# A change to a kernel

A Trainium2 kernel in raw Bass. Each change is traced through the code before it is run; then its result is given, and at the end why.

## The inputs

From the reference program:

~~~python
D_MODEL = 1024
BATCH = 1
SEQ = 256
DEPTH = 1
CHUNK = 64
N_MIXERS = 3
PLE_DIM = 256
D_FF = 4 * D_MODEL
NORM_EPS = 1e-6
SSM_GROUP = 16
SSM_GROUPS = D_MODEL // SSM_GROUP
SSM_STATE = 64
DT_MIN = 1e-3
DT_MAX = 1e-1
CONV_WIDTH = 3
FOX_HEAD_DIM = 64
FOX_HEADS = D_MODEL // FOX_HEAD_DIM
Q_BLOCK = 128
N_SSM_LAYERS = len(range(0, DEPTH, N_MIXERS))
N_CONV_LAYERS = len(range(1, DEPTH, N_MIXERS))
N_FOX_LAYERS = len(range(2, DEPTH, N_MIXERS))
DEPTH_2 = 2
GRID_W = 64
CTX_LEN = 256
HEAD_DIM = 64
BRANCH_WIDTH = D_MODEL // 2
FOURIER_GROUP_DIM = 64
FOURIER_GROUPS = BRANCH_WIDTH // FOURIER_GROUP_DIM
CONV_WIDTH_2 = BRANCH_WIDTH
CONV_KERNEL = 31
GQA_Q_HEADS = BRANCH_WIDTH // HEAD_DIM
GQA_GROUP = 4
GQA_KV_HEADS = GQA_Q_HEADS // GQA_GROUP
DIFF_QK_DIM = HEAD_DIM
DIFF_V_DIM = 2 * HEAD_DIM
DIFF_HEADS = BRANCH_WIDTH // DIFF_V_DIM
N_BRANCH = 4
FFN_HIDDEN = -(-8 * D_MODEL // (3 * 256)) * 256
ROPE_BASE = 10000.0
AXIS_ROT_DIM = HEAD_DIM // 2
EPS = 1e-6
def setup_inputs(seed=0):
    out = dict(first_inputs(seed))
    for name, value in second_inputs(seed + 1).items():
        if name != "x":
            out[name + "_2"] = value
    return out
def setup_inputs(seed=0):
    import zlib
    import numpy as np
    out = dict(_drawn_inputs(seed))
    spreads = {}
    factors = {'norm_ple': 8.0,
     'ssm_lam_re': 8.0,
     'ssm_lam_im': 2.874,
     'ssm_log_dt': 2.889,
     'ssm_b_re': 3.976,
     'ssm_b_im': 3.963,
     'ssm_c_re': 4.088,
     'ssm_c_im': 3.996,
     'norm_mix_2': 8.0,
     'conv_b_2': 8.0,
     'conv_ln_g_2': 8.0,
     'conv_ln_b_2': 8.0,
     'q_norm_2': 8.0,
     'k_norm_2': 8.0,
     'lam_q1_2': 4.267,
     'lam_k1_2': 3.067,
     'lam_q2_2': 3.862,
     'lam_k2_2': 5.504,
     'diff_norm_2': 8.0,
     'norm_ffn_2': 6.947,
     'final_norm_2': 2.908}
    for name, (base, spread) in spreads.items():
        noise = np.random.default_rng([zlib.crc32(name.encode()), seed]).standard_normal(out[name].shape)
        drawn = base * np.exp(spread * noise) if base else spread * noise
        out[name] = __import__('jax').numpy.asarray(drawn.astype(out[name].dtype))
    for name, factor in factors.items():
        out[name] = (out[name] * factor).astype(out[name].dtype)
    return out
~~~

## The kernel

This version passes the check below. Parts that the changes do not touch are left out, as marked.

~~~python
from contextlib import ExitStack
import numpy as np
import concourse.bass as bass
from concourse import mybir
F32 = mybir.dt.float32
F32R = mybir.dt.float32r
I32 = mybir.dt.int32
ALU = mybir.AluOpType
ACT = mybir.ActivationFunctionType
AX_X = mybir.AxisListType.X
P = 128
D = 1024
KD = D // P
SEQ = 256
CTX = 256
# ... lines 16 to 18 left out
GROUPS, GH, STATE = 64, 16, 64
CH = 8
NCH = SEQ // CH
PAIRS = GROUPS // 2
LAYERS = 2
BW = 512
TAPS = 31
# ... lines 26 to 30 left out
V_NMIX2, V_NFFN2, V_FIN2, V_CB, V_LG, V_LB, V_C, V_CC, V_DN = 384, 400, 416, 424, 432, 440, 448, 456, 464
C_ID, C_DFT, C_DIM, C_ROPE, C_EYE, C_SEL, C_END = 0, 128, 640, 896, 1024, 1040, 1072
C_REP, C_CHK, C_ALL = 1072, 1200, 1216
REP, CHK = 128, 256
# ... lines 35 to 61 left out
        self.eng, self.sem, self.n = eng, sem, 0
    def add(self, ins):
        ins.then_inc(self.sem, 1)
        self.n += 1
        return ins
    def value(self):
        return self.n
    def wait(self):
        self.eng.wait_ge(self.sem, self.value())
# ... lines 71 to 75 left out
def build(nc, A, out, spill):
    ctx = ExitStack()
    with ctx:
        base = [nc.sbuf_base]
        def at(name, shape, dt=F32, offset=None):
# ... lines 81 to 89 left out
        def sb(name, shape, dt=F32):
            return at(name, shape, dt)[0]
        def sem(name):
            return ctx.enter_context(nc.semaphore(name))
        const = sb("const", [P, C_END])
        ones = sb("ones", [P, P])
        vecs = sb("vecs", [P, 480])
# ... lines 97 to 104 left out
        xh = sb("xh", [P, KD, SEQ + CTX], F32R)
        xl = sb("xl", [P, KD, SEQ + CTX], F32R)
# ... lines 107 to 110 left out
        ident = const[:, C_ID:C_ID + P]
        gb = ctx.enter_context(nc.psum_tensor("gb", [P, 4, 512], F32))
        mb = ctx.enter_context(nc.psum_tensor("mb", [P, 4, 512], F32))
# ... lines 114 to 128 left out
        F = part_b("F", [P, 2, 8, 2, CH, GH])
        V = part_b("V", [P, NCH, 2, PAIRS])
        w1 = part_b("w1", [P, 4, 2, P])
# ... lines 132 to 134 left out
        gl = at("gl", [P, KD, 512], F32, offset=arena0)[0][:, :, 256:512].rearrange("p (s k) t -> p s k t", s=2)
        part_c = area(arena0 + 32768 + 8192, arena0 + 32768 + 16384)
        aP = part_c("aP", [P, CH + 1, 2, PAIRS])
        sq = part_c("sq", [P, D])
        tE = sq
        ss = part_c("ss", [P, 4, 2])
        chk = part_c("chk", [P, 2, GH])
        fac = part_c("fac", [P, NCH])
        sine = part_c("sine", [P, 1])
        part_w = area(arena0 + 32768 + 16384, arena0 + 65536)
        Bb = part_w("Bb", [P, 2, PAIRS, GH])
        Ct = part_w("Ct", [P, 2, PAIRS, 2 * GH])
        pw = part_w("pw", [P, CH + 1, 2, PAIRS])
        aS = part_w("aS", [P, 2, 2, PAIRS])
        part_d = area(arena1, end)
        E = part_d("E", [P, PAIRS, 2, CH, GH])
        toep_at = part_d.mark[0]
        toep = part_d("toep", [P, CH, GROUPS, GH])
        Fg = [F[:, 0], F[:, 1], F2, E[:, 24:32]]
# ... lines 154 to 158 left out
        U = part_d("U", [P, GROUPS, NCH])
        gain = at("gain", [P, PAIRS, GH], F32, offset=u_at)[0]
        s_at = part_d.mark[0]
        S = part_d("S", [P, NCH, 2, PAIRS])
        Bn = at("Bn", [P, 2, PAIRS, GH], F32, offset=s_at)[0]
        zeros = at("zeros", [P, GROUPS, GH], F32, offset=s_at + 4096)[0]
        Db = x[0:GH, 0:4, SEQ:SEQ + 256].rearrange("p k (g h) -> p k g h", h=GH)
        Dg = x[0:GH, 4:8, SEQ:SEQ + 256].rearrange("p k (g h) -> p k g h", h=GH)
        KT = at("KT", [P, 4, 2, 256], F32, offset=arena0)[0]
        part_d.mark[0] = (end - 3008) // 32 * 32
        sc = part_d("sc", [P, KD, 62])
# ... lines 170 to 248 left out
        s_small = sem("selectors_loaded")
        s_tab = sem("tables_loaded")
        s_pw = sem("powers_ready")
        s_aP = sem("chunk_powers_ready")
# ... lines 253 to 260 left out
        s_vc = sem("vectors_copied")
        s_Ctc = sem("c_copied")
        s_lc = sem("lambda_copied")
        s_th = sem("silu_tanh_ready")
        s_chk = sem("rstd_by_chunk_ready")
        s_fp5 = sem("factors_multiplied")
        s_fac = sem("factors_copied")
        s_F0 = sem("F_row_zero_copied")
        s_h32 = [sem(f"x_by_chunk_loaded{j}") for j in range(CH // 2)]
# ... lines 270 to 272 left out
        s_ac = sem("ada_group_copied")
# ... lines 274 to 286 left out
        s_sc = sem("silu_c_ready")
        s_F = sem("F_ready")
        s_w1t = sem("F_transposed")
        s_w1 = sem("w1_copied")
        s_w1u = sem("w1_used")
        s_E = sem("E_ready")
        s_ss = sem("squares_summed")
        s_U = sem("U_transposed")
        s_Uc = sem("U_copied")
        s_Vc = sem("V_copied")
        s_sk = sem("skip_ready")
        s_S = sem("states_ready")
        s_K = sem("K_multiplied")
        s_Kc = sem("K_copied")
# ... lines 301 to 307 stand in the diff
        s_yw = sem("gelu_argument")
        s_yt = sem("gelu_tanh")
        s_yg = sem("gelu_ready")
        s_xh = sem("operand_hi")
# ... lines 312 to 382 left out
        s_vz = sem("vectors_cleared")
# ... lines 384 to 396 left out
        glu = A["ssm_w_glu"][0]
# ... lines 398 to 404 left out
        p_glu = phase("glu", 8, 4, lambda it, j: cols(glu, it * 512 + (j // 2) * 256 + (0 if j % 2 else D)),
# ... lines 406 to 462 left out
        GROUPS_ADA = ((0, 12), (12, 24), (24, 40), (40, 48))
        FIRST_ADA = GROUPS_ADA[0][1]
# ... lines 465 to 486 left out
        def home(n, T):
            o = HOME.get(n, 0) if T == SEQ else 0
            return slice(o, o + T)
# ... lines 490 to 497 left out
            r = rawv(p.g[it * p.body + j] % RING, p.kts[j], p.cols)
            return r[:, :, h * P:h * P + P] if p.cols == 256 else r[:, h * kt:(h + 1) * kt, :]
        def split_half(t, p, j, h):
            kt, n = half_shape(p, j)
# ... lines 502 to 508 stand in the diff
        def load(sp, g):
            if g == 0:
                sp.wait_ge(s_U, 1)
            if g >= RING:
                last = RINGSEQ[g - RING]
                if last[0] == "ada":
                    sp.wait_ge(ada_used, last[1] + 1)
                else:
                    sp.wait_ge(w_ready, 2 * (last[1].m0 + last[2] + 1))
            now = RINGSEQ[g]
            if now[0] == "ada":
                l, b = divmod(now[1], ADA)
                sp.dma_start(rawv(g % RING, KD), cols(wada[l], b * 256)).then_inc(landed[g % RING], 16)
            else:
                p, (it, j) = now[1], divmod(now[2], now[1].body)
                if in_two(g):
                    for e, src in enumerate(p.halves(it, j)):
                        sp.dma_start(rawv(g % RING, p.kts[j], p.cols)[64 * e:64 * e + 64], src)\
# ... lines 527 to 537 stand in the diff
        for g in range(len(RINGSEQ)):
            landed_by.append((landed_by[g - RING] if g >= RING else 0) + (32 if in_two(g) else 16))
        def ring_landed(eng, g):
# ... lines 541 to 543 left out
        ada_acc = [gb[:, 3, 0:256], mb[:, 2, 0:256], mb[:, 3, 0:256], mb[:, 2, 0:256]]
        ada_out = [gb[:, 3, 256:320], mb[:, 2, 256:320], mb[:, 3, 256:320], mb[:, 2, 320:384]]
        def ada_block(pe, n):
            i, (n0, n1) = next((i, g) for i, g in enumerate(GROUPS_ADA) if g[0] <= n < g[1])
            ring_landed(pe, ada_g[n])
            if n == n0 and i == 3:
                pe.wait_ge(s_mod, 2)
            W, b, o = rawv(ada_g[n] % RING, KD), n - n0, ada_acc[i]
            for k in range(KD):
                c = 32 * (k % 4)
                ins = nc.tensor.matmul(o[c:c + 32, :], sc[:, k, 30 - 2 * b:62 - 2 * b], W[:, k, :],
                                       start=(b == 0 and k < 4), stop=(n == n1 - 1 and k >= 4))
            ins.then_inc(ada_used, 1)
        def ada_copy(act, i):
            act.wait_ge(ada_used, GROUPS_ADA[i][1])
            act.wait_ge(s_at, i)
            nc.scalar.copy(adat[:, :], ada_acc[i]).then_inc(s_ac, 1)
        def ada_select(pe, i):
            pe.wait_ge(s_ac, i + 1)
            for b in range(2):
# ... lines 564 to 569 stand in the diff
            a, h = FINAL[n]
            eng.wait_ge(s_on2, n + 1)
            hs = slice(512 * h, 512 * h + 512)
            eng.dma_start(out[0, a * P:(a + 1) * P, hs], onat[:, a, hs]).then_inc(s_out, 16)
        @block.sync
        def _(sp):
            sp.dma_start(const[:, 0:C_DFT], A["consts"][:, 0:C_DFT]).then_inc(s_const, 16)
# ... lines 577 to 585 left out
            sp.dma_start(lnat[:, 0, :], A["ssm_lam_re"][0].rearrange("(q g) p -> q (g p)", g=2)).then_inc(s_lnat, 16)
            sp.wait_ge(s_lnat, 16 * 3)
            xc = A["x"][0].rearrange("(c j) d -> j c d", j=CH)
            for ri, name in enumerate(("ssm_b_re", "ssm_b_im")):
                bn = A[name][0].rearrange("(q g) p h -> (g p) q h", g=2)
                for r in range(2):
                    sp.dma_start(Bn[:, ri, 16 * r:16 * r + 16, :], bn[:, 16 * r:16 * r + 16, :]).then_inc(s_Bn, 16)
            rowg = A["norm_mix"][0].rearrange("(q g h) -> g q h", g=2, h=GH)
            for g in range(2):
                sp.dma_start(gain[64 * g:64 * g + 64, :, :], rowg[g].partition_broadcast(64)).then_inc(s_Bn, 16)
            for j in range(CH):
                sp.dma_start(h32[:, CH - 1 - j, :], xc[j]).then_inc(s_h32[j // 2], 16)
            sp.dma_start(xnat[:, :, :], A["x"][0].rearrange("(a p) d -> p a d", p=P)).then_inc(s_xnat, 16)
            c_im = A["ssm_c_im"][0].rearrange("(r q g) h p -> r g q h p", r=4, g=2)
            for r in range(4):
                for g in range(2):
                    sp.dma_start(cnat[:, 1, r, 64 * g:64 * g + 64], c_im[r, g]).then_inc(s_gn, 16)
            sp.dma_start(const[:, C_EYE:C_END], A["consts"][:, C_EYE:C_END]).then_inc(s_small, 16)
            sp.dma_start(const[:, REP:CHK + GH], A["consts"][:, C_REP:C_ALL]).then_inc(s_small, 16)
            sp.wait_ge(s_vz, 1)
            nd = 0
            for r, n, k in vec:
                sp.dma_start(vnat[r:r + k, 0, :], rows(n)).then_inc(s_vnat, 16)
# ... lines 609 to 614 left out
            for n, k in vec3:
                sp.dma_start(vnat[r:r + k, 3, :], rows(n)).then_inc(s_vnat, 16)
# ... lines 617 to 619 left out
            sp.wait_ge(s_vz, 4)
            sp.wait_ge(s_ss, 1)
            sp.wait_ge(s_ct5, 1)
            for j in range(CH - 1):
                low = GH * (CH - 1 - j)
                sp.dma_start(toep[0:low, j, :, :], zeros[0:low, :, :]).then_inc(s_T0, 16)
            for g in range(len(RINGSEQ)):
# ... lines 627 to 634 stand in the diff
                        sp.wait_ge(s_xf, l + 1)
                        sp.dma_start(spill[:, :, 0:layer_T(l)], here).then_inc(s_xs, 16)
                    if g == L2[l]["b", 3].g[6]:
                        sp.wait_ge(s_xs, 16 * (l + 1))
                        sp.wait_ge(s_ott, l + 1)
                        sp.dma_start(here, spill[:, :, 0:layer_T(l)]).then_inc(s_xd, 16)
                load(sp, g)
            for n in range(1, len(FINAL), 2):
                final_store(sp, n)
            sp.wait_ge(s_out, 16 * 4)
# ... lines 645 to 652 left out
        def wait_drained(eng, p, it, j, more=0):
# ... lines 654 to 665 left out
        def split_hi(act, g, h):
            p, it, j = g
            m = p.m0 + it * p.body + j
            has_landed(act, p, it, j)
            if m >= 2:
                act.wait_ge(mm_done, 2 * (m - 2) + h + 1)
            nc.scalar.copy(split_half(wh, p, j, h), raw_half(p, it, j, h)).then_inc(hi_ready, 1)
# ... lines 673 to 682 left out
        def gemm_act(act, p, evac, before=None, tail=None, split_first=True):
# ... lines 684 to 813 left out
        def rsqrt(T1, ms, y, t, ib, total, scale, eps, wide=None):
            def step(ins):
                T1.add(ins)
                T1.wait()
# ... lines 818 to 831 left out
            def step(ins):
                T1.add(ins)
                T1.wait()
# ... lines 835 to 895 left out
        def squares(T1, ring, f, nf, ts, more=None):
# ... lines 897 to 1181 left out
        def heads_act(act, l, name, nt, more=None, ahead_of=None):
# ... lines 1183 to 1335 left out
        def branch4(pe, l, b, before=None):
# ... lines 1337 to 1400 left out
        def ffn2_pe(pe, p, T, pairs, after=None):
# ... lines 1402 to 1564 left out
            def step(ins):
                D1.add(ins)
                D1.wait()
# ... lines 1568 to 1592 left out
        def layer_dve(dve, D1, l):
# ... lines 1594 to 1599 left out
            def step(ins):
                D1.add(ins)
                D1.wait()
# ... lines 1603 to 1681 left out
            def tap_steps():
                for k in range(TAPS):
                    for f in range(4):
# ... lines 1685 to 1690 left out
                        else:
# ... lines 1692 to 1694 left out
                            src, dst = m if k > FROM_PSUM else a, m if FROM_PSUM <= k < TAPS - 1 else a
# ... lines 1696 to 1700 left out
            FROM_PSUM = (TAPS_FIRST + TAPS_ZF + TAPS_EARLY + TAPS_DFT + 3 * TAPS_0) // 4
# ... lines 1702 to 1753 left out
            def branch_dve(b, between=None):
                p = q["b", b]
                for it in range(2):
                    for j in range(0, 4, 2):
# ... lines 1758 to 1764 left out
                        dst = mix[:, 2 * pair:2 * pair + 2, 0:T]
# ... lines 1766 to 1902 left out
        def _(act):
            A1 = Tally(act, s_act)
# ... lines 1905 to 1909 left out
            nc.scalar.copy(sm[:, 0:3, :], mb[:, 1, 0:96].rearrange("p (a q) -> p a q", a=3)).then_inc(s_lc, 1)
            act.wait_ge(s_lc, 1)
            A1.add(nc.scalar.activation(sm[:, 3, :], sm[:, 2, :], ACT.Exp))
            A1.wait()
            act.sem_inc(s_dt, 1)
            act.wait_ge(s_mag, 1)
            A1.add(nc.scalar.activation(sm[:, 6, :], sm[:, 4, :], ACT.Exp))
            A1.wait()
# ... lines 1918 to 1921 left out
            A1.wait()
            act.sem_inc(s_sin, 1)
# ... lines 1924 to 1929 left out
            for a in range(2):
                if a:
                    A1.wait()
                A1.add(nc.scalar.activation(w1[:, :, :, :].rearrange("p a r m -> p (a r m)"), xnat[:, a, :], ACT.Square,
                                            accum_out=ss[:, 0, a:a + 1]))
            A1.wait()
# ... lines 1936 to 1941 stand in the diff
                    act.wait_ge(s_U, 1)
                if r == 2:
# ... lines 1944 to 2011 stand in the diff
            act.dma_start(pnat[:, :, :], A["p"][0, 0].rearrange("(a p) d -> p a d", p=P)).then_inc(s_p, 16)
            operand_act(act, 0, sqr)
            def relu(it, j):
                multiplied(act, p_m1, it, j)
                nc.scalar.activation(two(th, j % 2, SEQ), gview(p_m1, j, SEQ), ACT.Relu)\
                    .then_inc(drained[unit(p_m1, j)[0]], 1)
                act.wait_ge(s_r, 4 * it + (j + 1))
                nc.scalar.copy(hidh[:, slice(it * 8 + 2 * j, it * 8 + 2 * j + 2), :], two(pr, j % 2, SEQ)).then_inc(s_rq, 1)
            gemm_act(act, p_m1, relu)
            ada_copy(act, 1)
            gemm_act(act, p_m2, lambda it, j: None, tail=lambda: squares_act(act, 1, sqr), split_first=False)
            act.wait_ge(s_pn, 1)
            nc.scalar.copy(pth[:, :, :], gb[:, 3, :].rearrange("p (k t) -> p k t", k=2)).then_inc(s_ph, 1)
# ... lines 2025 to 2049 left out
        def _(pool):
# ... lines 2051 to 2071 left out
            for n, lo in ((1, 2), (2, 3), (4, 5)):
# ... lines 2073 to 2076 left out
                tmp = sm[:, 20:20 + n, :]
# ... lines 2078 to 2084 left out
            def e_half(r, ri):
                q = slice(8 * r, 8 * r + 8)
                shape = [P, 8, CH, GH]
                pj = [pw[:, 1:CH + 1, k, q].rearrange("p j q -> p q j").unsqueeze(3).to_broadcast(shape) for k in range(2)]
                lw = [Ct[:, k, q, 0:GH].unsqueeze(2).to_broadcast(shape) for k in range(2)]
                tmp = tE[:, :].rearrange("p (q j h) -> p q j h", q=8, h=GH)
                dst = E[:, 8 * r:8 * r + 8, ri, :, :]
                P1.add(g_.tensor_tensor(dst, pj[0], lw[ri], ALU.mult))
                pstep(g_.tensor_tensor(tmp, pj[1], lw[1 - ri], ALU.mult))
                pstep(g_.tensor_tensor(dst, dst, tmp, (ALU.add, ALU.subtract)[ri]))
# ... lines 2095 to 2194 left out
        def _(pe):
# ... lines 2196 to 2201 left out
            nc.tensor.transpose(mb[:, 1, 64:96], lnat[:, 2, :], ident[0:PAIRS, 0:PAIRS]).then_inc(s_lt, 1)
# ... lines 2203 to 2208 left out
            for k in range(KD):
                for a in range(2):
                    ins = nc.tensor.transpose(gb[:, k // 2, (k % 2) * 256 + a * P:(k % 2) * 256 + a * P + P],
                                              xnat[:, a, k * P:k * P + P], ident)
            ins.then_inc(s_xt, 1)
            pe.wait_ge(s_lc, 1)
            pe.wait_ge(s_xg, CH)
            for g in range(GROUPS):
                ins = nc.tensor.transpose(mb[:, g // 16, (g % 16) * NCH:(g % 16) * NCH + NCH],
# ... lines 2218 to 2334 stand in the diff
                        pe.wait_ge(s_xl, 8 * n + k + 1)
                return need
            def selection(group, at):
                return lambda i: ada_select(pe, group) if i == at else None
            gemm_pe(pe, p_glu, SEQ, X2("glu", SEQ), operand(0), selection(0, 0))
            norm_pe(pe, 0, sqr, diag, lambda: ada_block(pe, ada_tail["glu"][3]))
# ... lines 2341 to 2387 left out
        def _(dve):
            D1 = Tally(dve, s_dve)
            v = nc.vector
            def step(ins):
                D1.add(ins)
                D1.wait()
# ... lines 2394 to 2419 left out
            dve.sem_inc(s_ang, 1)
# ... lines 2421 to 2434 left out
            dve.sem_inc(s_pw, 1)
# ... lines 2436 to 2446 left out
            step(v.tensor_tensor(sm[:, 17, :], sm[:, 17, :], sm[:, 18, :], ALU.subtract))
            D1.add(v.tensor_tensor(sm[:, 15, :], sm[:, 15, :], sm[:, 19, :], ALU.mult))
            step(v.tensor_tensor(sm[:, 17, :], sm[:, 17, :], sm[:, 19, :], ALU.mult))
            dve.wait_ge(s_Bn, 16 * 6)
            cf = [sm[:, k, :].unsqueeze(2).to_broadcast([P, PAIRS, GH]) for k in (15, 17)]
            cmul(Bb[:, 0, :, :], Bb[:, 1, :, :], Bn[:, 0, :, :], Bn[:, 1, :, :], cf[0], cf[1],
                 tE[:, 0:PAIRS * GH].rearrange("p (q h) -> p q h", h=GH))
# ... lines 2454 to 2459 stand in the diff
            for a in range(2):
# ... lines 2461 to 2478 stand in the diff
                if r == 3:
                    dve.wait_ge(s_U, 1)
                J = CH - 1
                pv = gb[:, 0, 0:16 * J].rearrange("p (r j q) -> p r j q", r=2, j=J)
                for ri in range(2):
                    D1.add(v.tensor_copy(pv[:, ri], pw[:, 1:CH, ri, 8 * r:8 * r + 8]))
                D1.wait()
                for ri, op in ((0, ALU.subtract), (1, ALU.add)):
                    for q0, q1 in ((0, 3), (3, 6), (6, 8)):
                        n = q1 - q0
                        shape = [P, n, J, GH]
                        tmp = gb[:, 0, 16 * J:16 * J + n * J * GH].rearrange("p (q j h) -> p q j h", q=n, h=GH)
                        pj = [pv[:, k, :, q0:q1].rearrange("p j q -> p q j").unsqueeze(3).to_broadcast(shape)
                              for k in range(2)]
                        lw = [Bb[:, k, 8 * r + q0:8 * r + q1, :].unsqueeze(2).to_broadcast(shape) for k in range(2)]
                        dst = Fg[r][:, q0:q1, ri, 1:CH, :]
                        D1.add(v.tensor_tensor(dst, pj[0], lw[ri], ALU.mult))
# ... lines 2496 to 2507 stand in the diff
                                 fac[:, :].unsqueeze(1).to_broadcast([P, GROUPS, NCH]), ALU.mult))
            dve.sem_inc(s_Uc, 1)
            f_group(1)
            f_group(2)
            f_group(3)
            dve.wait_ge(s_Db, 32)
            step(v.tensor_tensor(Db, Db, Dg, ALU.mult))
# ... lines 2515 to 2526 stand in the diff
            def advance(nxt, cur, add, i, n):
                t = tS[:, 0:n, :, :]
                ar = aP[:, (1, CH)[i], 0, :].unsqueeze(1).unsqueeze(1).to_broadcast([P, n, 2, PAIRS])
                ai = aS[:, i, :, :].unsqueeze(1).to_broadcast([P, n, 2, PAIRS])
# ... lines 2531 to 2546 left out
            dve.wait_ge(s_Vc, 4)
# ... lines 2548 to 2554 left out
            dve.wait_ge(s_E, 3)
            n_c = (G4 - 1, 7, PAIRS)
            c0 = [Sg[:, 1:G4, 0, ri, :].unsqueeze(2).to_broadcast([P, *n_c]) for ri in range(2)]
            pa = [aP[:, 1:CH, ri, :].unsqueeze(1).to_broadcast([P, *n_c]) for ri in range(2)]
            L = [Sg[:, 1:G4, 1:8, ri, :] for ri in range(2)]
            t0, t1 = (a[:, 0:(G4 - 1) * 7 * PAIRS].rearrange("p (g n q) -> p g n q", g=G4 - 1, q=PAIRS)
                      for a in (w1[:, :, :, :].rearrange("p a r m -> p (a r m)"), tE))
            for ri, op in ((0, ALU.subtract), (1, ALU.add)):
                D1.add(v.tensor_tensor(t0, pa[0], c0[ri], ALU.mult))
                step(v.tensor_tensor(t1, pa[1], c0[1 - ri], ALU.mult))
# ... lines 2565 to 2592 stand in the diff
                    gelu_argument(d)
                if d:
                    gelu_lo(d - 1)
            def gated_residual(p, T, more=None):
# ... lines 2597 to 2614 left out
                dve.sem_inc(s_res, 1)
# ... lines 2616 to 2675 left out
def kernel(**inputs):
# ... lines 2677 to 2680 left out
    for name in _INS + ["consts"]:
        a = np.ascontiguousarray(shape_constants() if name == "consts" else inputs[name])
        arrays[f"in_{name}"] = a
        A[name] = nc.dram_tensor(f"in_{name}", a.shape, mybir.dt.from_np(a.dtype), kind="ExternalInput").ap()
# ... lines 2685 to 2689 left out
~~~

## The check

Each version is built for the chip and then run in the instruction-level simulator with its race detector on. The run must end, and the outputs must be finite and agree with the reference within bounds. A version can fail by a data race, a semaphore race, a deadlock, NaN or inf, wrong values, a read of memory that it has not written, or a refusal by the build. The simulator fills memory that was never written with NaN and refuses most reads of bytes that still belong to an earlier tile.

## Change 1, to the kernel above

~~~diff
--- before.py
+++ after.py
@@ -301,7 +301,7 @@
         s_KT = sem("K_transposed_multiplied")
         s_KTc = sem("K_transposed_copied")
         s_yv = sem("Y_transposed_to_features")
-        s_T = sem("toeplitz_placed")
+        s_T = [sem(f"toeplitz_half_placed{i}") for i in range(2)]
         s_T0 = sem("toeplitz_zeroed")
         s_Y = sem("Y_multiplied")
         s_y2 = sem("y_squared")
@@ -502,7 +502,6 @@
             o = h * (SLOT // 2)
             return t[:, (p.m0 + j) % 2, o:o + kt * n].rearrange("p (k n) -> p k n", k=kt)
         NVEC = 5 + 2 + 9
-        TOEP_AT = 7
         TABLES_AT = 40
         def layer_T(l):
             return SEQ + CTX if l == 0 else SEQ
@@ -527,11 +526,12 @@
                             .then_inc(landed[g % RING], 16)
                     return
                 sp.dma_start(rawv(g % RING, p.kts[j], p.cols), p.src(it, j)).then_inc(landed[g % RING], 16)
-        def toep_dma(sp):
-            sp.wait_ge(s_Kc, 2)
+        def toep_dma(act, i):
+            act.wait_ge(s_Kc, 2 * (i + 1))
+            here = slice(32 * i, 32 * i + 32)
             for j in range(CH - 1):
                 low = GH * (CH - 1 - j)
-                sp.dma_start(toep[low:P, j, :, :], toep[0:P - low, CH - 1, :, :]).then_inc(s_T, 16)
+                act.dma_start(toep[low:P, j, here, :], toep[0:P - low, CH - 1, here, :]).then_inc(s_T[i], 16)
         def in_two(g):
             return RINGSEQ[g][0] == "w" and RINGSEQ[g][1].halves is not None and RINGSEQ[g][2] % 2 == 1
         landed_by = []
@@ -564,6 +564,15 @@
                 ins = nc.tensor.matmul(ada_out[i][:, 32 * b:32 * b + 32], adat[:, b * P:b * P + P],
                                        const[:, C_SEL:C_END], start=True, stop=True)
             ins.then_inc(s_at, 1)
+        def lag_view(i, b):
+            return mb[:, 1 + 2 * i, 256 * b:256 * b + 256]
+        v_bank = [mb[:, 0, :], mb[:, 1, :], mb[:, 2, :], mb[:, 0, :]]
+        def turn_bank(q):
+            return (gb[:, 2, :], mb[:, 3, :], gb[:, 1, :])[q % 3] if q < 24 else gb[:, 1 + q % 2, :]
+        def y_view(d):
+            return mb[:, 2 + d % 2, 0:SEQ]
+        def gated_view(d):
+            return mb[:, 2 + d % 2, SEQ:2 * SEQ]
         block = ctx.enter_context(nc.Block())
         FINAL = [(a, h) for a in range(2) for h in range(2)]
         def final_store(eng, n):
@@ -627,8 +636,6 @@
                 if g == TABLES_AT:
                     sp.wait_ge(s_fp5, 1)
                     sp.dma_start(const[:, C_DFT:C_EYE], A["consts"][:, C_DFT:C_EYE]).then_inc(s_tab, 16)
-                if g == TOEP_AT:
-                    toep_dma(sp)
                 for l in range(LAYERS):
                     here = x[:, :, 0:layer_T(l)]
                     if g == L2[l]["zf"].g[1]:
@@ -1936,6 +1943,20 @@
             act.sem_inc(s_ss, 1)
             act.wait_ge(s_xt, 1)
             nc.scalar.copy(x[:, :, 0:SEQ], gb[:, :, :].rearrange("p b (k t) -> p (b k) t", k=2)).then_inc(s_x1, 1)
+            def copy_lags(i):
+                act.wait_ge(s_K, i + 1)
+                lags = toep[:, CH - 1, :, :].rearrange("p (q b) h -> p b q h", b=2)
+                for b in range(2):
+                    nc.scalar.copy(lags[:, b, 16 * i:16 * i + 16, :],
+                                   lag_view(i, b).rearrange("p (q h) -> p q h", h=GH))\
+                        .then_inc(s_Kc, 1)
+                toep_dma(act, i)
+            def turn_lags(i):
+                act.wait_ge(s_KT, i + 1)
+                banks = ((mb[:, 1, :], mb[:, 3, :]), (gb[:, 1, :], gb[:, 2, :]))[i]
+                for b in range(2):
+                    ins = nc.scalar.copy(KT[:, 2 * i:2 * i + 2, b, :], banks[b].rearrange("p (r n) -> p r n", r=2))
+                ins.then_inc(s_KTc, 1)
             def f_row_zero(r):
                 act.wait_ge(s_Bb, 1)
                 if r == 3:
@@ -1944,68 +1965,67 @@
                     act.wait_ge(s_vt, 1)
                 for ri in range(2):
                     nc.scalar.copy(Fg[r][:, :, ri, 0, :], Bb[:, ri, 8 * r:8 * r + 8, :]).then_inc(s_F0, 1)
+            f_row_zero(0)
+            f_row_zero(1)
+            act.wait_ge(s_fp5, 1)
+            nc.scalar.copy(fac[:, :], gb[:, 3, 0:NCH]).then_inc(s_fac, 1)
             act.wait_ge(s_ct5, 1)
             act.wait_ge(s_vz, 3)
             nc.scalar.copy(Ct[:, 0, :, 0:GH], gb[:, 1, :].rearrange("p (q h) -> p q h", h=GH)).then_inc(s_Ctc, 1)
             nc.scalar.mul(Ct[:, 1, :, 0:GH], gb[:, 2, :].rearrange("p (q h) -> p q h", h=GH), -1.0).then_inc(s_Ctc, 1)
-            act.wait_ge(s_fp5, 1)
-            nc.scalar.copy(fac[:, :], gb[:, 3, 0:NCH]).then_inc(s_fac, 1)
-            f_row_zero(0)
-            f_row_zero(1)
             act.wait_ge(s_vt, 1)
             nc.scalar.copy(vecs[:, :], gb[:, 1, 0:480]).then_inc(s_vc, 1)
-            act.wait_ge(s_vc, 1)
-            act.wait_ge(s_vz, 2)
-            A1.add(nc.scalar.activation(sc[:, :, 30:31], vecs[:, V_C:V_C + 8].rearrange("p (k o) -> p k o", o=1),
-                                        ACT.Tanh, scale=0.5))
-            A1.add(nc.scalar.activation(sc[:, :, 31:32], vecs[:, V_CC:V_CC + 8].rearrange("p (k o) -> p k o", o=1),
-                                        ACT.Tanh, scale=0.5))
-            A1.wait()
-            act.sem_inc(s_th, 1)
+            def silu_tanh():
+                act.wait_ge(s_vc, 1)
+                act.wait_ge(s_vz, 2)
+                A1.add(nc.scalar.activation(sc[:, :, 30:31], vecs[:, V_C:V_C + 8].rearrange("p (k o) -> p k o", o=1),
+                                            ACT.Tanh, scale=0.5))
+                A1.add(nc.scalar.activation(sc[:, :, 31:32], vecs[:, V_CC:V_CC + 8].rearrange("p (k o) -> p k o", o=1),
+                                            ACT.Tanh, scale=0.5))
+                A1.wait()
+                act.sem_inc(s_th, 1)
             def v_copy(r):
                 act.wait_ge(s_w1u, 8 * (r + 1))
                 nc.scalar.copy(V[:, :, :, 8 * r:8 * r + 8].rearrange("p c r q -> p q r c"),
-                               mb[:, r, :].rearrange("p (q r c) -> p q r c", r=2, c=NCH)).then_inc(s_Vc, 1)
-            f_row_zero(2)
-            f_row_zero(3)
+                               v_bank[r].rearrange("p (q r c) -> p q r c", r=2, c=NCH)).then_inc(s_Vc, 1)
             for q in range(PAIRS):
+                if q == 4:
+                    silu_tanh()
+                if q in (12, 20):
+                    f_row_zero(2 + (q - 12) // 8)
+                if q == 24:
+                    turn_lags(0)
                 act.wait_ge(s_w1t, q + 1)
                 if q >= 4:
                     act.wait_ge(s_w1u, q - 3)
-                nc.scalar.copy(w1[:, q % 4, :, :], gb[:, 1 + q % 2, 0:256].rearrange("p (r m) -> p r m", r=2))\
+                nc.scalar.copy(w1[:, q % 4, :, :], turn_bank(q)[:, 0:256].rearrange("p (r m) -> p r m", r=2))\
                     .then_inc(s_w1, 1)
                 if q % 8 == 0 and q:
                     v_copy(q // 8 - 1)
             v_copy(3)
-            for i, banks in enumerate((gb[:, 1:3, :], mb[:, 2:4, :])):
-                act.wait_ge(s_KT, i + 1)
-                nc.scalar.copy(KT[:, 2 * i:2 * i + 2, :, :], banks.rearrange("p b (r n) -> p r b n", r=2))\
-                    .then_inc(s_KTc, 1)
-            act.wait_ge(s_K, 1)
-            lags = toep[:, CH - 1, :, :].rearrange("p (q b) h -> p b q h", b=2)
-            for b in range(2):
-                nc.scalar.copy(lags[:, b, :, :], mb[:, b, :].rearrange("p (q h) -> p q h", h=GH)).then_inc(s_Kc, 1)
+            copy_lags(0)
+            turn_lags(1)
+            copy_lags(1)
             def gelu_square(d):
                 act.wait_ge(s_yv, d + 1)
-                nc.scalar.activation(gl[:, d % 2, 1, :], gl[:, d % 2, 0, :], ACT.Square).then_inc(s_y2, 1)
+                nc.scalar.activation(gl[:, d % 2, 1, :], y_view(d), ACT.Square).then_inc(s_y2, 1)
             def gelu_tanh(d):
                 act.wait_ge(s_yw, d + 1)
                 nc.scalar.activation(gl[:, d % 2, 2, :], gl[:, d % 2, 1, :], ACT.Tanh,
                                      scale=0.7978845608028654 * 0.044715).then_inc(s_yt, 1)
             def gelu_hi(d):
                 act.wait_ge(s_yg, d + 1)
-                nc.scalar.mul(xh[:, d, home("glu", SEQ)], gl[:, d % 2, 3, :], 0.5).then_inc(s_xh, 1)
+                nc.scalar.mul(xh[:, d, home("glu", SEQ)], gated_view(d), 0.5).then_inc(s_xh, 1)
             for d in range(KD):
                 gelu_square(d)
                 if d:
                     gelu_hi(d - 1)
                 gelu_tanh(d)
-                if d == 5:
+                if d == 3:
                     act.wait_ge(s_E, 4)
                     act.wait_ge(s_S, 1)
-                if d > 4:
-                    for h in ((0, 1), (0,), (1,))[d - 5]:
-                        split_hi(act, (p_glu, 0, (0, 1, 1)[d - 5]), h)
+                if 3 <= d < 7:
+                    split_hi(act, (p_glu, 0, (d - 3) // 2), (d - 3) % 2)
             gelu_hi(KD - 1)
             ada_copy(act, 0)
             gemm_act(act, p_glu, pair_tanh(act, p_glu, SEQ), tail=lambda: squares_act(act, 0, sqr), split_first=False)
@@ -2218,117 +2238,129 @@
                                           xg[:, g, :, :], ident[0:NCH, 0:NCH])
             ins.then_inc(s_U, 1)
             pe.wait_ge(s_x1, 1)
+            pe.wait_ge(s_small, 32)
+            pe.wait_ge(s_chk, 1)
+            for a in range(2):
+                ins = nc.tensor.matmul(gb[:, 3, GH * a:GH * a + GH], const[:, REP:CHK], chk[:, a, :], start=True, stop=True)
+            ins.then_inc(s_fp5, 1)
             pe.wait_ge(s_cnat, 16 * 8)
             pe.wait_ge(s_gn, 16 * 8)
             for ri in range(2):
                 for r in range(4):
                     ins = nc.tensor.transpose(gb[:, 1 + ri, r * P:r * P + P], cnat[:, ri, r, :], ident)
             ins.then_inc(s_ct5, 1)
-            pe.wait_ge(s_small, 32)
-            pe.wait_ge(s_chk, 1)
-            for a in range(2):
-                ins = nc.tensor.matmul(gb[:, 3, GH * a:GH * a + GH], const[:, REP:CHK], chk[:, a, :], start=True, stop=True)
-            ins.then_inc(s_fp5, 1)
             pe.wait_ge(s_vnat, 16 * NVEC)
             pe.wait_ge(s_Ctc, 2)
             for a in range(4):
                 ins = nc.tensor.transpose(gb[:, 1, a * P:a * P + P], vnat[:, a, :], ident)
             ins.then_inc(s_vt, 1)
             warm(2, 2)
-            pe.wait_ge(s_vc, 1)
             def w1_transposes(q):
                 if q % 8 == 0:
                     pe.wait_ge(s_F, q // 8 + 1)
                     pe.wait_ge(s_F0, 2 * (q // 8 + 1))
-                if q >= 2:
-                    pe.wait_ge(s_w1, q - 1)
+                if q == 2:
+                    pe.wait_ge(s_vc, 1)
+                if q >= 3:
+                    pe.wait_ge(s_w1, q - 2 if q < 26 else q - 1)
                 for ri in range(2):
-                    ins = nc.tensor.transpose(gb[:, 1 + q % 2, ri * P:ri * P + P],
-                                              Fg[q // 8][:, q % 8, ri, :, :], ident)
+                    ins = nc.tensor.transpose(turn_bank(q)[:, ri * P:ri * P + P], Fg[q // 8][:, q % 8, ri, :, :], ident)
                 ins.then_inc(s_w1t, 1)
             lo_, hi_ = slice(0, 64), slice(64, 128)
             def v_products(q):
                 pe.wait_ge(s_w1, q + 1)
+                if q == 24:
+                    pe.wait_ge(s_Vc, 1)
                 for ri in range(2):
                     for g in range(2):
                         c = (q % 8) * 64 + ri * 32
-                        ins = nc.tensor.matmul(mb[64 * g:64 * g + 64, q // 8, c:c + NCH],
+                        ins = nc.tensor.matmul(v_bank[q // 8][64 * g:64 * g + 64, c:c + NCH],
                                                w1[:, q % 4, ri, 64 * g:64 * g + 64], U[:, 2 * q + g, :],
                                                start=True, stop=True)
                 ins.then_inc(s_w1u, 1)
-            pe.wait_ge(s_Uc, 1)
-            for q in range(PAIRS + 1):
-                if q < PAIRS:
-                    w1_transposes(q)
-                if q:
-                    v_products(q - 1)
-                if q in (8, 16, 24):
-                    if q == 8:
-                        pe.wait_ge(s_sc, 1)
-                    ada_block(pe, q // 8 - 1)
             halves = (lo_, hi_)
             def k_products(i):
-                banks = (gb[:, 1:3, :], mb[:, 2:4, :])[i]
+                banks = ((mb[:, 1, :], mb[:, 3, :]), (gb[:, 1, :], gb[:, 2, :]))[i]
                 for blk in range(4):
                     for ri in range(2):
                         for c in range(4):
                             q = 16 * i + 4 * blk + c
                             for b, rows in enumerate(halves):
-                                ins = nc.tensor.matmul(banks[32 * c:32 * c + 32, b, P * blk:P * blk + P],
+                                ins = nc.tensor.matmul(banks[b][32 * c:32 * c + 32, P * blk:P * blk + P],
                                                        Ct[rows, ri, q, :],
                                                        Fg[q // 8][rows, q % 8, ri, :, :].rearrange("p j h -> p (j h)"),
                                                        start=(ri == 0), stop=(ri == 1))
                 ins.then_inc(s_KT, 1)
+            def skip_products():
+                pe.wait_ge(s_KTc, 1)
+                pe.wait_ge(s_sk, 1)
+                for i in range(2):
+                    for b in range(2):
+                        nc.tensor.matmul(lag_view(i, b), ident[0:GH, :],
+                                         Db[:, 2 * i:2 * i + 2].rearrange("p k (q b) h -> p b k q h", b=2)[:, b],
+                                         start=(b == 0), stop=False)
             def k_back(i):
                 pe.wait_ge(s_KTc, i + 1)
                 pick = ident.rearrange("p (c h) -> p c h", h=32)[:, :, 0:GH]
                 for blk in range(4):
                     for b in range(2):
-                        o = 64 * (4 * i + blk)
+                        o = 64 * blk
                         r, h = 2 * i + blk // 2, blk % 2
-                        ins = nc.tensor.matmul(mb[:, b, o:o + 64], KT[:, r, b, P * h:P * h + P], pick,
-                                               start=False, stop=(i == 1 and blk == 3))
-                if i == 1:
-                    ins.then_inc(s_K, 1)
-            pe.wait_ge(s_Ctc, 2)
+                        ins = nc.tensor.matmul(lag_view(i, b)[:, o:o + 64], KT[:, r, b, P * h:P * h + P], pick,
+                                               start=False, stop=(blk == 3 and b == 1))
+                ins.then_inc(s_K, 1)
+            BEFORE = {8: (0, 1), 16: (2, 3, 4), 24: (5,)}
+            pe.wait_ge(s_Uc, 1)
+            for q in range(PAIRS + 1):
+                for n in BEFORE.get(q, ()):
+                    if n == 0:
+                        pe.wait_ge(s_sc, 1)
+                    ada_block(pe, n)
+                if q == 24:
+                    pe.wait_ge(s_w1, 24)
+                    pe.wait_ge(s_Vc, 2)
+                    k_products(0)
+                if q < PAIRS:
+                    w1_transposes(q)
+                if q:
+                    v_products(q - 1)
+                if q == 29:
+                    skip_products()
+                if q == 30:
+                    k_back(0)
             pe.wait_ge(s_w1, PAIRS)
-            k_products(0)
-            pe.wait_ge(s_Vc, 4)
             k_products(1)
-            pe.wait_ge(s_sk, 1)
-            for b in range(2):
-                nc.tensor.matmul(mb[:, b, :], ident[0:GH, :],
-                                 Db.rearrange("p k (q b) h -> p b k q h", b=2)[:, b], start=True, stop=False)
-            k_back(0)
+            for n in (6, 7):
+                ada_block(pe, n)
             k_back(1)
-            for n in range(3, 6):
+            for n in range(8, FIRST_ADA):
                 ada_block(pe, n)
-            pe.wait_ge(s_S, 1)
             pe.wait_ge(s_T0, 16 * (CH - 1))
-            pe.wait_ge(s_T, 16 * (CH - 1))
-            pe.wait_ge(s_Kc, 2)
             pe.wait_ge(s_Vc, 4)
             def y_products(d):
                 if d >= 2:
                     pe.wait_ge(s_yv, d - 1)
                 if d % 2 == 0:
                     pe.wait_ge(s_E, d // 2 + 1)
-                o = [[mb[32 * c:32 * c + 32, 2 * (d % 2) + b, 0:P] for b in range(2)] for c in range(4)]
+                if d % 4 == 0:
+                    pe.wait_ge(s_Kc, 4)
+                    pe.wait_ge(s_T[d // 4], 16 * (CH - 1))
+                o = [[mb[32 * c:32 * c + 32, d % 2, b * P:b * P + P] for b in range(2)] for c in range(4)]
                 for b in range(2):
                     for c in range(4):
                         g = 2 * (4 * d + c) + b
-                        nc.tensor.matmul(o[c][b], U[:, g, :], toep[:, :, g, :], start=True, stop=False)
+                        nc.tensor.matmul(o[c][b], U[:, g, :], toep[:, :, g, :], start=(b == 0), stop=False)
+                if d == 0:
+                    pe.wait_ge(s_S, 1)
                 for ri in range(2):
                     for c in range(4):
                         q = 4 * d + c
                         for b, rows in enumerate(halves):
                             ins = nc.tensor.matmul(o[c][b], S[rows, :, ri, q], E[rows, q, ri, :, :],
-                                                   start=False, stop=(ri == 1))
+                                                   start=False, stop=(ri == 1 and b == 1))
                 ins.then_inc(s_Y, 1)
             for d in range(KD):
                 y_products(d)
-                if 6 + d < FIRST_ADA:
-                    ada_block(pe, 6 + d)
             def operand(n):
                 def need(it, j, k):
                     if j == 0 and it == 0:
@@ -2454,6 +2486,18 @@
             step(v.tensor_tensor(Bb[:, :, :, :], Bb[:, :, :, :],
                                  gain[:, :, :].unsqueeze(1).to_broadcast([P, 2, PAIRS, GH]), ALU.mult))
             dve.sem_inc(s_Bb, 1)
+            def outer(dst, r, low, ri, op):
+                q, J = slice(8 * r, 8 * r + 8), dst.shape[2]
+                shape = [P, 8, J, GH]
+                pj = [pw[:, 1:J + 1, k, q].rearrange("p j q -> p q j").unsqueeze(3).to_broadcast(shape) for k in range(2)]
+                lw = [low[:, k, q, 0:GH].unsqueeze(2).to_broadcast(shape) for k in range(2)]
+                tmp = tE[:, 0:8 * J * GH].rearrange("p (q j h) -> p q j h", q=8, h=GH)
+                D1.add(v.tensor_tensor(dst, pj[0], lw[ri], ALU.mult))
+                step(v.tensor_tensor(tmp, pj[1], lw[1 - ri], ALU.mult))
+                step(v.tensor_tensor(dst, dst, tmp, op))
+            for ri, op in ((0, ALU.subtract), (1, ALU.add)):
+                outer(Fg[0][:, :, ri, 1:CH, :], 0, Bb, ri, op)
+            dve.sem_inc(s_F, 1)
             dve.wait_ge(s_ss, 1)
             rsqrt(D1, ss[:, 1, :], ss[:, 2, :], ss[:, 3, :], ss[:, 0, :], ss[:, 0, :], 1.0 / D, EPS)
             dve.wait_ge(s_small, 32)
@@ -2461,18 +2505,12 @@
                 D1.add(v.tensor_scalar(chk[:, a, :], const[:, CHK:CHK + GH], ss[:, 2, a:a + 1], None, ALU.mult))
             D1.wait()
             dve.sem_inc(s_chk, 1)
-            def outer(dst, j0, r, low, op0, op1):
-                q = slice(8 * r, 8 * r + 8)
-                pj = [pw[:, j0:j0 + CH, ri, q][:, 0:dst[0].shape[2]].rearrange("p j q -> p q j").unsqueeze(3)
-                      .to_broadcast([P, 8, dst[0].shape[2], GH]) for ri in range(2)]
-                lw = [low[:, ri, q, 0:GH].unsqueeze(2).to_broadcast([P, 8, dst[0].shape[2], GH]) for ri in range(2)]
-                tmp = tE[:, 0:8 * dst[0].shape[2] * GH].rearrange("p (q j h) -> p q j h", q=8, h=GH)
-                for ri, op in ((0, op0), (1, op1)):
-                    D1.add(v.tensor_tensor(dst[ri], pj[0], lw[ri], ALU.mult))
-                    step(v.tensor_tensor(tmp, pj[1], lw[1 - ri], ALU.mult))
-                    step(v.tensor_tensor(dst[ri], dst[ri], tmp, op))
+            dve.wait_ge(s_aP, 1)
+            for i, n in enumerate((1, CH)):
+                D1.add(v.tensor_scalar(aS[:, i, 0, :], aP[:, n, 1, :], -1.0, None, ALU.mult))
+                D1.add(v.tensor_copy(aS[:, i, 1, :], aP[:, n, 1, :]))
             def f_group(r):
-                if r == 0:
+                if r == 1:
                     dve.wait_ge(s_x1, 1)
                 if r == 2:
                     dve.wait_ge(s_vt, 1)
@@ -2496,12 +2534,12 @@
                         step(v.tensor_tensor(tmp, pj[1], lw[1 - ri], ALU.mult))
                         step(v.tensor_tensor(dst, dst, tmp, op))
                 dve.sem_inc(s_F, 1)
-            def e_group(r):
-                dve.wait_ge(s_K, 1)
-                dve.wait_ge(s_E, 3)
-                outer([E[:, 8 * r:8 * r + 8, ri, :, :] for ri in range(2)], 1, r, Ct, ALU.add, ALU.subtract)
-                dve.sem_inc(s_E, 1)
-            f_group(0)
+            def e_half(r, ri):
+                if ri == 0:
+                    dve.wait_ge(s_K, 2)
+                outer(E[:, 8 * r:8 * r + 8, ri, :, :], r, Ct, ri, (ALU.add, ALU.subtract)[ri])
+                if ri:
+                    dve.sem_inc(s_E, 1)
             dve.wait_ge(s_U, 1)
             dve.wait_ge(s_fac, 1)
             step(v.tensor_tensor(U[:, :, :], mb[:, :, :].rearrange("p b (g c) -> p (b g) c", c=NCH),
@@ -2515,12 +2553,7 @@
             v.tensor_tensor(Db, Db, const[0:GH, C_EYE:C_SEL].unsqueeze(1).unsqueeze(1)
                             .to_broadcast([GH, 4, 16, GH]), ALU.mult).then_inc(s_sk, 1)
             dve.wait_ge(s_T0, 16 * (CH - 1))
-            D1.add(v.memset(S[:, 0, :, :], 0.0))
-            dve.wait_ge(s_aP, 1)
-            for i, n in enumerate((1, CH)):
-                D1.add(v.tensor_scalar(aS[:, i, 0, :], aP[:, n, 1, :], -1.0, None, ALU.mult))
-                D1.add(v.tensor_copy(aS[:, i, 1, :], aP[:, n, 1, :]))
-            D1.wait()
+            step(v.memset(S[:, 0, :, :], 0.0))
             G4 = NCH // 8
             Sg = S[:, :, :, :].rearrange("p (g i) r q -> p g i r q", i=8)
             Vg = V[:, :, :, :].rearrange("p (g i) r q -> p g i r q", i=8)
@@ -2565,28 +2598,29 @@
                 step(v.tensor_tensor(L[ri], L[ri], t0, ALU.add))
                 step(v.tensor_tensor(L[ri], L[ri], t1, op))
             dve.sem_inc(s_S, 1)
-            e_group(3)
             def turn_y(d):
                 dve.wait_ge(s_Y, d + 1)
-                v.transpose(gl[:, d % 2, 0, :].rearrange("p (c j) -> p j c", j=CH),
-                            mb[:, 2 * (d % 2):2 * (d % 2) + 2, 0:P].rearrange("p a (j h) -> p j a h", j=CH))\
+                v.transpose(y_view(d).rearrange("p (c j) -> p j c", j=CH),
+                            mb[:, d % 2, 0:2 * P].rearrange("p (a j h) -> p j a h", a=2, j=CH))\
                     .then_inc(s_yv, 1)
             def gelu_argument(d):
                 dve.wait_ge(s_y2, d + 1)
-                y, w = gl[:, d % 2, 0, :], gl[:, d % 2, 1, :]
+                y, w = y_view(d), gl[:, d % 2, 1, :]
                 v.scalar_tensor_tensor(w, w, 1.0 / 0.044715, y, ALU.add, ALU.mult).then_inc(s_yw, 1)
             def gelu_gate(d):
                 dve.wait_ge(s_yt, d + 1)
-                y, t, g = (gl[:, d % 2, k, :] for k in (0, 2, 3))
+                y, t, g = y_view(d), gl[:, d % 2, 2, :], gated_view(d)
                 v.scalar_tensor_tensor(g, t, 1.0, y, ALU.add, ALU.mult).then_inc(s_yg, 1)
             def gelu_lo(d):
                 dve.wait_ge(s_xh, d + 1)
-                v.scalar_tensor_tensor(xl[:, d, home("glu", SEQ)], gl[:, d % 2, 3, :], 0.5,
+                v.scalar_tensor_tensor(xl[:, d, home("glu", SEQ)], gated_view(d), 0.5,
                                        xh[:, d, home("glu", SEQ)].bitcast(F32),
                                        ALU.mult, ALU.subtract).then_inc(s_xl, 1)
             for d in range(KD + 1):
                 if d < KD:
                     turn_y(d)
+                if d < 2:
+                    e_half(3, d)
                 if d:
                     gelu_gate(d - 1)
                 if d < KD:
~~~

### Trace

1. The hunks in order.
   - `s_T` becomes two semaphores.
   - `TOEP_AT` goes. `toep_dma(act, i)` moves to the ACT queue, one half of 32 groups each.
   - New views: `lag_view` (mb1, mb3), `v_bank` (mb0, 1, 2, 0), `turn_bank` (gb2, mb3, gb1, then gb1/gb2), `y_view` and `gated_view` (mb2/mb3).
   - ACT gets `copy_lags`, `turn_lags`, a new order of `fac`, `Ct` and F row zero, and `silu_tanh` at q 4.
   - PE moves `s_fp5` before `s_ct5`, uses three turning banks, runs K in halves and ada earlier, and puts y in one bank per d.
   - DVE builds F group 0 with `outer` on `tE`, computes aS earlier, halves E group 3, and keeps gelu in PSUM.

2. DVE F group 0. `outer(Fg[0][:, :, ri, 1:CH, :], 0, Bb, ...)` has J=7 and reads pw[1:8], with tmp 8*7*16=896 of 1024. The signs (subtract, add) match the old group. Does `tE` race with Pool's `e_half`? Pool reads Ct, written after `s_ct5`. PE issues that only after `pe.wait_ge(s_chk, 1)`, and DVE raises `s_chk` after these steps. The moved PE block orders them, provided Pool waits for Ct in its left-out lines.

3. Does F[0] lose protection with `s_x1`? The old wait covered the gb0 scratch, which `outer` does not use. Sync clears toep after `s_ss` and `s_ct5`, which fits xnat and cnat lying there rather than under F. The placement lines are left out. `f_group(1)`, the first user of gb0, takes the wait now.

4. aS needs `s_aP` earlier. Could Pool be held by `s_th`, now raised only at ACT q=4, after Uc? The printed Pool text places the aP loop before `e_half`. The lines around it are left out, so nothing printed closes a cycle.

5. Turning banks. q=0 uses gb2 (free by `s_Ctc` 2), q=1 uses mb3 (free by `s_Uc`), and q=2 uses gb1 after `pe.wait_ge(s_vc, 1)`. q=3 waits s_w1>=1, so copy 0 has left gb2. At q=23, gb1 waits 21, covering q=20. At q=24, gb1 was last used by q=23, and PE waits s_w1 24. q=25 takes gb2, whose last user was 21, and waits 23. q=26 takes gb1 and waits 25, so copy 24 is done. q=31 waits 30 for 29. All hold.

6. V banks. q 24..31 return to mb0 after `pe.wait_ge(s_Vc, 1)`. k_products(0) writes mb1 and mb3 after s_Vc 2 and s_w1 24. ACT reaches 24 w1 copies with w1u 20, and v_copy(1) runs in its q=16 trip, so neither wait blocks. ACT q=24 waits s_KT 1, which PE raises before transpose 24. F0 counts 6 and 8 are raised at ACT q=12 and q=20, before PE q=16 and q=24 need them.

7. ada at q=8 waits s_sc. `silu_tanh` at ACT q=4 needs only `s_vc` and `s_vz`, and w1t 4 comes earlier. The gb3 factors were copied before Ct on ACT, hence before `s_vt` on PE.

8. K groups. Each quadrant c and bank b has ri 0 with start, then ri 1, and nothing lies between them in that bank and quadrant. The row halves stay in separate banks. KT(0) overwrites what may be F[0] (both sit near arena0), after `s_KT` 1. F[0] has no reader left, because k_products(1) reads groups 2 and 3.

9. skip_products at q=29 waits KTc 1, so mb1 and mb3 have been read. The b=0 matmul starts the whole bank on all quadrants. b=1 finds clear bits and overwrites. k_back(0) at q=30 adds into mb1, k_back(1) later into mb3. v products between them write mb0 and the transposes write gb, so no start clears those bits. Columns: 4 blocks of 64 give 256, matching 16 pairs of 16.

10. `turn_lags` increments only on its second copy. Does PE see the first? The Trainium skill's PSUM page calls the ScalarE queue strict FIFO and engine updates completion-based. The later copy's increment therefore follows the earlier copy.

11. copy_lags(0) writes toep while k_products(1) may read F2. F2 waits on `s_vt`, while clearing toep does not, so F2 appears to lie outside toep; its definition is left out. The DMAs wait s_Kc 2 and 4. They copy rows 0:P-low into low:P, disjoint from the zeroed rows. y waits s_T0 112, s_Kc 4, s_T[0] 112 at d=0 and s_T[1] 112 at d=4, where g=32 begins. Each half has its own semaphore, so the counts do not mix.

12. y products. b=0 starts quadrant c of bank d%2 at columns 0:128. b=1 takes 128:256 with start False over clear bits. The state matmuls then add. turn_y reads `(a j h)` from the same bank, the right layout. d=1 writes mb1, whose lags were read (s_Kc 4). d=0 writes mb0 after s_Vc 4. Reuse at d=2 waits s_yv 1.

13. Do the state matmuls collide? `halves` are rows 0:64 and 64:128, two row tiles, and now both write bank d%2, quadrant c, one after the other. The old code gave each b its own bank. "PSUM — Partial Sum Buffer" states that writes from different row tiles of one tiling mode into one bank × quadrant collide on silicon. The columns are disjoint and the engine is one queue. A race check by bytes and by pairs of engines sees nothing here, while a check of row tiles would refuse it. The printed lines do not show which. This stays open as a chip hazard.

14. gelu. DVE turn_y(d) writes mb[2+d%2]. ACT square reads it after yv while DVE works on the other bank in gate(d-1). gelu_argument(d) waits y2. ACT hi(d-1) reads bank 2+(d-1)%2 after yg while DVE is in bank 2+d%2. gelu_lo(d-1) waits xh, and only then does turn_y(d+1) enter that bank. Each VectorE op has one PSUM tensor input, and any PSUM output is fp32, which is legal.

15. mb2 was V group 2, read by s_Vc 4; mb3 was lag(1), read by s_Kc 4. Could the glu matmul for k=0 enter mb2 or mb3 before gelu_lo(7)? The old turn_y(6) and turn_y(7) read all four mb banks under the same early start, so j=0 must lie in gb. j=1 follows all of j=0, whose k=7 waits for xh and xl 8.

16. E group 3. `e_half(3, 0)` waits s_K 2, which follows every read of Fg[3]. DVE passed `s_E` 3 before it raised `s_S`, so tE is free and the fourth increment is ordered. y_products(6) waits 4, raised at DVE d=1, which waits s_Y 2. No cycle.

17. Splits now run at d=3..6 as (0,0),(0,1),(1,0),(1,1), the same sequence as before, behind s_E 4 and s_S 1. Ring slots free sooner, because ada 6..11 precede y. Sync no longer waits s_Kc, so no load is held by it.

18. Weighing. The counts, banks and bits that are printed agree. The riskiest new access is the pair of row halves in one bank in `y_products`. Its numeric side is closed by `start=(b == 0)`, and its collision side is not closed by any line. The remaining risks are unseen placements and Pool order. The forecast is a pass, with a bank conflict report as the leading alternative.

Verdict before the run: it passes the check (chance of passing: 66 in 100).

### Result

The version failed with a data race.

~~~text
PsumBankConflict: PSUM bank conflict (core 0): PE WRITE(mb) and the earlier PE WRITE(mb) both use PSUM bank 4, partitions 0-31, and nothing orders them: the earlier instruction is PE instruction #549 and engine PE is only synchronized with PE instructions through #508. PSUM collision: two Tensor Engine matmuls from different row tiles (stationary operands at SBUF partitions 0 and 64, tiling mode 64x32) write the same PSUM bank quadrant (partitions 0-31 and 0-31) without ordering. The PE array runs different row tiles of one tiling mode concurrently; on trn2 this is NRT error 1004 (PSUM_COLLISION) at 4 or more fp32 columns per matmul and silently wrong sums at 1-2 columns.
Prior Instruction I-5494 :  PE Matmult wait:S[states_ready]>=1 out=[dt.float32@mb_set:[[2048, 32], [1, 128]]] in=[dt.float32@E_81_set:[[8192, 64], [1, 128]], dt.float32@S_89_set:[[2048, 64], [64, 32]]] start_tensor_calc=False stop_tensor_calc=False tile_size=(64, 32) tile_position=(0, 0) 
Current Instruction I-5495 :  PE Matmult out=[dt.float32@mb_set+128:[[2048, 32], [1, 128]]] in=[dt.float32@E_81_set+524288:[[8192, 64], [1, 128]], dt.float32@S_89_set+131072:[[2048, 64], [64, 32]]] start_tensor_calc=False stop_tensor_calc=False tile_size=(64, 32) tile_position=(64, 0) 
~~~

## Trying a fix

Step 13 found this. In `y_products(0)`, I-5494 (PE #549) uses tile (0, 0) and I-5495 uses tile (64, 0), both in bank 4, which is `mb[:, 0]`; PE is synchronized only through #508. The second row half needs a wait on the first half's completion.

~~~diff
--- before.py
+++ after.py
@@ -305,4 +305,5 @@
         s_T0 = sem("toeplitz_zeroed")
         s_Y = sem("Y_multiplied")
+        s_Yr = sem("Y_first_rows_multiplied")
         s_y2 = sem("y_squared")
         s_yw = sem("gelu_argument")
@@ -2353,11 +2354,13 @@
                 if d == 0:
                     pe.wait_ge(s_S, 1)
-                for ri in range(2):
-                    for c in range(4):
-                        q = 4 * d + c
-                        for b, rows in enumerate(halves):
+                for b, rows in enumerate(halves):
+                    if b:
+                        pe.wait_ge(s_Yr, d + 1)
+                    for ri in range(2):
+                        for c in range(4):
+                            q = 4 * d + c
                             ins = nc.tensor.matmul(o[c][b], S[rows, :, ri, q], E[rows, q, ri, :, :],
                                                    start=False, stop=(ri == 1 and b == 1))
-                ins.then_inc(s_Y, 1)
+                    ins.then_inc(s_Y if b else s_Yr, 1)
             for d in range(KD):
                 y_products(d)
~~~

All eight matmuls of rows 0 to 63 now precede one increment of `s_Yr`, and rows 64 to 127 start only after count d + 1, so no two row tiles are unordered in a bank. Reuse at d + 2 is ordered through `s_yv`. Each output still adds ri 0 and then ri 1. The count cannot block, since its increment precedes the wait on PE. One more semaphore and a hidden fault in the later gelu or glu lines remain as risks. Chance of passing: 83 in 100.

The patched version passed the check.

The run confirms that waiting on `s_Yr` before the rows from 64 closes the conflict; the patched version was not run on a chip. The patch cures the fault and keeps one `mb` bank per d. It gives up the overlap of the two row halves within each d. The cause says the second half "needs a wait"; a bank of its own for each half would also do. `k_products` already has that, so nothing printed remains to mend.

## Why change 1 failed

The deciding rule is in the message and on the Trainium skill's PSUM page: different row tiles of one tiling mode may not write one bank × quadrant together, and software must order them. Disjoint columns do not help. Before the change, the index `2 * (d % 2) + b` gave each half its own bank.

A chip would be harmed: at 128 columns per matmul, both sources give error 1004.

The trace in hindsight. Step 13 found the exact pair and the rule, then failed to decide: "The printed lines do not show which. This stays open as a chip hazard." It left open that the checker might compare only bytes and pairs of engines. The printed check does not name PSUM bank conflicts, but it fails a version for a data race, and the skill page gives this case as a collision that software must order. The finding should have become the verdict. In the failing version no `wait_ge` stands inside `for b, rows in enumerate(halves)`, which settles the order without any left-out line.

Step 18 repeats the error with "its collision side is not closed by any line" and still forecasts a pass. Step 8 had noted for `k_products` that "The row halves stay in separate banks", the very property that `y_products` lost. The turning-bank counts in step 5 hold.

To carry over. When a change packs matmul outputs into fewer PSUM banks, compare the start partitions of the operands of matmuls that share a bank and quadrant. Different row tiles of one tiling mode can collide there, even on disjoint columns, unless the later matmul waits for the earlier one to complete; queue order alone is not enough.
